# A change to a kernel

A Trainium2 kernel in raw Bass. Each change is traced through the code before it is run; then its result is given, and at the end why.

## The inputs

From the reference program:

~~~python
D_MODEL = 1024
BATCH = 1
SEQ = 512
DEPTH = 1
N_HEADS_A = D_MODEL // 128
HEAD_DIM_A = 64
A_QK_WIDTH = N_HEADS_A * 2 * HEAD_DIM_A
A_V_WIDTH = N_HEADS_A * 2 * HEAD_DIM_A
N_HEADS_B = D_MODEL // 128
DK_B = 128
DV_B = 128
B_QK_WIDTH = N_HEADS_B * DK_B
B_V_WIDTH = N_HEADS_B * DV_B
CONV_B = 4
CHUNK_B = 64
N_BRANCH = 2
D_FF = ((8 * D_MODEL // 3 + 127) // 128) * 128
CONV_FF = 3
D_PLE = 256
N_BUCKETS = 32
MAX_DISTANCE = 128
Q_BLOCK = 128
EPS = 1e-6
NEG_INF = -1e30
SPLITS = (A_QK_WIDTH, A_QK_WIDTH, A_V_WIDTH, B_QK_WIDTH, B_QK_WIDTH, B_V_WIDTH, B_V_WIDTH, N_HEADS_B, N_HEADS_B, N_BRANCH * D_MODEL)
D_IN = sum(SPLITS)
kernel_name = "hybrid_diffattn_gdn_convffn_block"
_drawn_inputs = setup_inputs
def setup_inputs(seed: int = 0) -> dict:
    key = jax.random.key(seed)
    ks = jax.random.split(key, 26)
    f32 = jnp.float32
    nrm = lambda k, shape, s: jax.random.normal(k, shape, f32) * s
    gain = lambda k, shape: 1.0 + 0.02 * jax.random.normal(k, shape, f32)
    dt = jnp.exp(jax.random.uniform(ks[10], (DEPTH, N_HEADS_B), f32, math.log(1e-3), math.log(1e-1)))
    return {
        "x": nrm(ks[0], (BATCH, SEQ, D_MODEL), 1.0),
        "p": nrm(ks[1], (DEPTH, BATCH, SEQ, D_PLE), 1.0),
        "w_in": nrm(ks[2], (DEPTH, D_MODEL, D_IN), D_MODEL ** -0.5),
        "attn_norm": gain(ks[3], (DEPTH, D_MODEL)),
        "qnorm_a": gain(ks[4], (DEPTH, HEAD_DIM_A)),
        "knorm_a": gain(ks[5], (DEPTH, HEAD_DIM_A)),
        "lam_a": nrm(ks[6], (DEPTH, 4, HEAD_DIM_A), 0.1),
        "subln_a": gain(ks[7], (DEPTH, 2 * HEAD_DIM_A)),
        "rel_bias": nrm(ks[8], (N_BUCKETS, N_HEADS_A), 0.3),
        "conv_b": nrm(ks[9], (DEPTH, CONV_B, 2 * B_QK_WIDTH + B_V_WIDTH), CONV_B ** -0.5),
        "a_log_b": jnp.log(jax.random.uniform(ks[11], (DEPTH, N_HEADS_B), f32, 1.0, 16.0)),
        "dt_bias_b": dt + jnp.log(-jnp.expm1(-dt)),
        "onorm_b": gain(ks[12], (DEPTH, DV_B)),
        "w_br_a": nrm(ks[13], (DEPTH, A_V_WIDTH, D_MODEL), A_V_WIDTH ** -0.5),
        "w_br_b": nrm(ks[14], (DEPTH, B_V_WIDTH, D_MODEL), B_V_WIDTH ** -0.5),
        "w_out": nrm(ks[15], (DEPTH, D_MODEL, D_MODEL), D_MODEL ** -0.5),
        "ffn_norm": gain(ks[16], (DEPTH, D_MODEL)),
        "w_up": nrm(ks[17], (DEPTH, D_MODEL, 2 * D_FF), D_MODEL ** -0.5),
        "conv_ff": nrm(ks[18], (DEPTH, CONV_FF, 2 * D_FF), CONV_FF ** -0.5),
        "conv_ff_bias": nrm(ks[19], (DEPTH, 2 * D_FF), 0.01),
        "w_down": nrm(ks[20], (DEPTH, D_FF, D_MODEL), D_FF ** -0.5),
        "ple_norm": gain(ks[21], (DEPTH, D_MODEL)),
        "w_ple_gate": nrm(ks[22], (DEPTH, D_MODEL, D_MODEL), D_MODEL ** -0.5),
        "w_ple_proj": nrm(ks[23], (DEPTH, D_PLE, D_MODEL), D_PLE ** -0.5),
    }
def setup_inputs(seed=0):
    import zlib
    import numpy as np
    out = dict(_drawn_inputs(seed))
    spreads = {}
    factors = {'attn_norm': 3.555,
     'qnorm_a': 7.974,
     'knorm_a': 6.906,
     'subln_a': 52.531,
     'onorm_b': 42.52,
     'ffn_norm': 12.279,
     'conv_ff_bias': 24.311,
     'ple_norm': 200.0,
     'rel_bias': 4.738,
     'p': 8.0,
     'w_ple_gate': 8.0,
     'w_ple_proj': 8.0}
    for name, (base, spread) in spreads.items():
        noise = np.random.default_rng([zlib.crc32(name.encode()), seed]).standard_normal(out[name].shape)
        drawn = base * np.exp(spread * noise) if base else spread * noise
        out[name] = __import__('jax').numpy.asarray(drawn.astype(out[name].dtype))
    for name, factor in factors.items():
        out[name] = (out[name] * factor).astype(out[name].dtype)
    return out
~~~

## The kernel

This version passes the check below. Parts that the changes do not touch are left out, as marked.

~~~python
import math
from contextlib import ExitStack
import numpy as np
import concourse.bass as bass
from concourse import mybir
F32 = mybir.dt.float32
F32R = mybir.dt.float32r
ALU = mybir.AluOpType
ACT = mybir.ActivationFunctionType
AX_X = mybir.AxisListType.X
P = 128
T = 512
NT = T // P
D = 1024
KD = D // P
H = 8
# ... lines 17 to 21 left out
PLE = 256
KP = PLE // P
# ... lines 24 to 26 left out
COLS = {"qa": 0, "ka": D, "va": 2 * D, "qb": 3 * D, "kb": 4 * D, "vb": 5 * D, "zb": 6 * D,
# ... lines 28 to 31 left out
PA_ATTN, PA_FFN, PA_PLE, PA_CONV, PA_QN, PA_KN, PA_SUB, PA_ON = 0, 8, 16, 24, 120, 121, 122, 123
# ... lines 33 to 59 left out
        self.number = number
        self.slot = slot
        self.arrival = arrival
        self.bank = bank
        self.uses = uses
class Segment:
    def __init__(self, stream, turns, slots, banks):
        self.first, self.turns, self.slots, self.banks = stream.count, turns, slots, banks
        self.slot0, self.bank0 = dict(stream.slot), dict(stream.bank)
        stream.count += turns * len(slots)
        for s in slots:
            stream.slot[s] = stream.slot.get(s, 0) + turns
        for b in banks:
            stream.bank[b] = stream.bank.get(b, 0) + turns
    def at(self, n, turn=0):
        turn, n = turn + n // len(self.slots), n % len(self.slots)
        s, b = self.slots[n], self.banks[n]
        return Chunk(turn * len(self.slots) + (self.first + n), s,
                     turn * self.slots.count(s) + (self.slot0.get(s, 0) + self.slots[:n].count(s) + 1),
                     b, turn * self.banks.count(b) + (self.bank0.get(b, 0) + self.banks[:n].count(b)))
# ... lines 80 to 84 left out
class Stream:
    def __init__(self):
        self.count, self.slot, self.bank = 0, {}, {3: 1}
        self.ba = Segment(self, 1, [0], [0])
        self.first = Segment(self, 1, [1, 2, 3], [1, 0, 2])
        self.lead = Segment(self, 1, [0, 1, 2, 3, 0, 1], [1, 0, 2, 1, 2, 0])
        self.heads = Segment(self, H - 2, [2, 3, 0, 1, 2, 0, 1], [1, 0, 2, 1, 0, 2, 1])
# ... lines 92 to 98 stand in the diff
        for name, n in FFN_ORDER:
            if name == "up":
# ... lines 101 to 108 left out
def build(nc, x, p, w_in, attn_norm, qnorm_a, knorm_a, lam_a, subln_a, rel_bias, conv_b, a_log_b,
          dt_bias_b, onorm_b, w_br_a, w_br_b, w_out, ffn_norm, w_up, conv_ff, conv_ff_bias, w_down,
          ple_norm, w_ple_gate, w_ple_proj, consts, out):
    stream = Stream()
    ctx = ExitStack()
    with ctx:
        def sb(name, shape, dt=F32, stack=ctx):
            return stack.enter_context(nc.sbuf_tensor(name, shape, dt))
        sems = {}
        def sem(name):
            if name not in sems:
                sems[name] = ctx.enter_context(nc.semaphore(name))
            return sems[name]
# ... lines 122 to 124 left out
        hn_hi = sb("hn_hi", [P, KD, T], F32R)
        hn_lo = sb("hn_lo", [P, KD, T], F32R)
        sq = sb("sq", [P, C_HOT * P])
        pt = sb("pt", [P, 3 * P])
        sm = sb("sm", [P, 64])
        def const(n):
            return sq[:, n * P:(n + 1) * P]
        ident, flip, cum, half, ones, mask = map(const, range(6))
        room = ExitStack()
        mx_hi = sb("mx_hi", [P, KD, T], F32R, room)
        mx_lo = sb("mx_lo", [P, KD, T], F32R, room)
# ... lines 136 to 142 left out
        o_a = sb("o_a", [P, H, T])
# ... lines 144 to 154 stand in the diff
        prow = sb("prow", [P, 3, P], F32, first)
# ... lines 156 to 166 left out
        qb, kb, vb, zb = (sb(n, [P, T], F32, ws) for n in ("qb", "kb", "vb", "zb"))
# ... lines 168 to 180 left out
        ws = ExitStack()
        oa_hi, oa_lo, ob_hi, ob_lo = (
            sb(n, [P, H, T], F32R, ws) for n in ("oa_hi", "oa_lo", "ob_hi", "ob_lo"))
        x_back = sb("x_back", [P, NT, D], F32, ws)
        sg = [sb(f"sg{n}", [P, T], F32, ws) for n in range(2)]
        ws.close()
        ws = ExitStack()
# ... lines 188 to 197 left out
        yT = [sb(f"yT{n}", [P, T], F32, late) for n in range(2)]
        late.close()
        ws.close()
        bank = [ctx.enter_context(nc.psum_tensor(f"bank{b}", [P, T], F32)) for b in range(8)]
        def tiles(b):
            return bank[b][:, :].rearrange("p (t c) -> p t c", c=P)
        dram_line = nc.dram_tensor("bias_line", (H, LINE), F32, kind="Internal").ap()
        w_in0, w_up0, w_down0, gate0, proj0 = w_in[0], w_up[0], w_down[0], w_ple_gate[0], w_ple_proj[0]
        bra0, brb0, wout0 = w_br_a[0], w_br_b[0], w_out[0]
# ... lines 207 to 214 left out
        def dyn(t, i):
            return t[:, bass.ds(i, 1), :].rearrange("p a t -> p (a t)")
# ... lines 217 to 219 left out
        high_ready, low_ready, product_ready = sem("w_high"), sem("w_low"), sem("product")
        bank_free = [sem(f"bank_read{b}") for b in range(4)]
        block = ctx.enter_context(nc.Block())
        @block.sync
        def _(sp):
            def load(c, w, col0, k=KD, row0=0):
                if not isinstance(c.number, int):
                    split = sp.to_reg(c.number - 2)
                    sp.wait_ge(sem("consts_in"), 16)
                    sp.wait_ge(low_ready, split)
                elif c.number > 2:
                    sp.wait_ge(low_ready, c.number - 2)
                src = w[row0:row0 + k * P, bass.ds(col0, P)].rearrange("(k p) n -> p k n", p=P)
                sp.dma_start(raw[c.slot][:, 0:k, :], src).then_inc(arrived[c.slot], 16)
            for t in range(NT):
                sp.dma_start(x_tok[:, t, :], x[0, t * P:(t + 1) * P, :]).then_inc(sem(f"x_in{t}"), 16)
                if t == 0:
                    sp.dma_start(sq[:, :], consts[:, 0:C_HOT * P]).then_inc(sem("consts_in"), 16)
# ... lines 238 to 248 left out
            for plane, row, src in rows:
                sp.dma_start(prow[row:row + src.shape[0], plane, :], src).then_inc(sem("params_in"), 16)
            for half_ in range(2):
                for row, src in ((PA_QN, qnorm_a), (PA_KN, knorm_a)):
                    sp.dma_start(prow[row:row + 1, 0, half_ * 64:half_ * 64 + 64], src).then_inc(sem("params_in"), 16)
            sp.dma_start(hot[:, :], consts[0:33, C_HOT * P:]).then_inc(sem("small_in"), 16)
            sp.dma_start(tab[0:32, :], rel_bias).then_inc(sem("small_in"), 16)
            sp.dma_start(lamr[:, :, :], lam_a[0].partition_broadcast(P)).then_inc(sem("small_in"), 16)
            sp.dma_start(alog[:, :], a_log_b[0].partition_broadcast(P)).then_inc(sem("small_in"), 16)
            sp.dma_start(dtb[:, :], dt_bias_b[0].partition_broadcast(P)).then_inc(sem("small_in"), 16)
# ... lines 259 to 263 left out
            sp.wait_ge(sem("line_ready"), 1)
            sp.dma_start(dram_line, line[:, :]).then_inc(sem("line_out"), 16)
            sp.wait_ge(sem("line_out"), 16)
            skew = bass.AP(tensor=dram_line.tensor, offset=0, ap=[[1, P], [LINE, H], [1, 256]])
            sp.dma_start(slope[:, :, :], skew).then_inc(sem("slope_in"), 16)
            for n, name in enumerate(LEAD[3:]):
                load(stream.lead.at(3 + n), w_in0, COLS[name] + (AHEAD[name] - 1) * P)
            with sp.Fori(0, H - 2) as h:
                for n, name in enumerate(TURN):
                    load(stream.heads.at(n, h), w_in0, h * P + (COLS[name] + AHEAD[name] * P))
# ... lines 274 to 284 stand in the diff
            with sp.Fori(0, KD // 4) as n:
                for q in range(4):
                    load(stream.out.at(q, n), wout0, n * (4 * P) + q * P)
            for name, part in FFN_ORDER:
                if name == "up":
# ... lines 290 to 293 left out
                    if part == 0:
                        sp.wait_ge(product_ready, stream.up[0].first)
                        sp.dma_start(p_tok[:, :, :], p[0, 0].rearrange("(t q) c -> q t c", q=P)).then_inc(sem("p_in"), 16)
# ... lines 297 to 308 left out
            with sp.Fori(0, KD) as n:
                sp.wait_ge(sem("y_ready"), n + 1)
                sp.dma_start(out[0, :, bass.ds(n * P, P)].rearrange("(t p) c -> p t c", p=P),
                             y_tok[:, :, bass.ds(n * P, P)]).then_inc(sem("stored"), 16)
            sp.wait_ge(sem("stored"), 16 * KD)
        @block.gpsimd
        def _(pool):
            def split(c, k=KD):
                pool.wait_ge(high_ready, c.number + 1)
                pool.tensor_tensor(wlo[c.slot][:, 0:k, :], raw[c.slot][:, 0:k, :],
                                   whi[c.slot][:, 0:k, :].bitcast(F32), ALU.subtract).then_inc(low_ready, 1)
            def both(c):
                if isinstance(c.number, int):
                    come, multiplied = c.arrival * 16, c.number - 2
                else:
                    come, multiplied = pool.to_reg(c.arrival * 16), pool.to_reg(c.number - 2)
                    pool.wait_ge(sem("consts_in"), 16)
                pool.wait_ge(arrived[c.slot], come)
                pool.wait_ge(product_ready, multiplied)
                pool.tensor_copy(whi[c.slot][:, :, :], raw[c.slot][:, :, :]).then_inc(high_ready, 1)
                split(c)
# ... lines 330 to 333 left out
            with pool.Fori(0, H - 2) as h:
                for n in range(7):
                    both(stream.heads.at(n, h))
# ... lines 337 to 349 stand in the diff
                else:
                    segments.append((stream.down[part], [FFN_PARTS[part]] * 4))
            segments.append((stream.ple, [KD, KP] * 2))
            for seg, ks in segments:
                with pool.Fori(0, seg.turns) as n:
                    for q in range(4):
                        split(seg.at(q, n), ks[q])
        @block.tensor
# ... lines 358 to 369 stand in the diff
                                       start=(i == 0 and n == 0), stop=last)
                    if i < k - 1:
                        yield
                if more is not None:
                    mm = more(acc)
                mm.then_inc(product_ready, 1)
                yield
            def run(*gens):
                for g in gens:
                    for _ in g:
                        pass
            class Fill:
                def __init__(self, *gens):
                    self.gens = list(gens)
                def step(self, n=1):
                    for _ in range(n):
                        while self.gens:
                            try:
                                next(self.gens[0])
                                break
                            except StopIteration:
                                self.gens.pop(0)
# ... lines 392 to 400 left out
            pe.transpose(bank[7][:, 2 * P:2 * P + 88], prow[0:88, 2, :], ident[0:88, 0:88]).then_inc(sem("params_T"), 1)
            pe.matmul(bank[6][0:H, 0:LINE], tab[:, :], hot[:, :], start=True, stop=True).then_inc(sem("line_mm"), 1)
# ... lines 403 to 430 left out
            def qk_sum(h, n, c):
                pe.wait_ge(sem("a_sq"), h * 2 + (n + 1))
                pe.matmul(bank[c.bank][:, :], half, sqr[n][:, :], start=True, stop=True).then_inc(sem("a_sum"), 1)
            def v_turn(h):
                pe.wait_ge(sem("va_raw"), h + 1)
                pe.wait_ge(sem("oa_done"), h + 1)
# ... lines 437 to 441 left out
            pe.wait_ge(sem("bias_ready"), H // 2)
            def scores(h, i):
                if i == 0:
                    pe.wait_ge(sem("qka_ready"), h * 2 + 3)
                    if not isinstance(h, int) or h > 0:
                        pe.wait_ge(sem("b_r"), h * 2)
# ... lines 448 to 466 left out
            def b_sum(h, n):
# ... lines 468 to 479 stand in the diff
                    for t in range(NT):
# ... lines 481 to 487 left out
                    pe.wait_ge(sem("ob_done"), h + 1)
# ... lines 489 to 495 stand in the diff
                if delta:
# ... lines 497 to 500 left out
                if attention:
# ... lines 502 to 517 stand in the diff
                        pe.wait_ge(sem("xi"), h * 5 + n)
# ... lines 519 to 527 stand in the diff
                        if n < 5:
                            for t in range(NT):
                                mm = pe.matmul(tiles(5)[:, t, :], xt[:, t, :], ui[:, t, :], start=True, stop=True)
                            mm.then_inc(sem("level_v"), 1)
# ... lines 532 to 538 stand in the diff
                        scores(a, n // 2 + 1)
                    if n == 2 and more_a:
                        qk_sum(h + 2, 1, at("ka"))
                if delta:
                    pe.wait_ge(sem("xt"), h * 6 + 6)
                    for t in range(NT):
                        mm = pe.matmul(tiles(5)[:, t, :], kbe[:, t, :], xt[:, t, :], start=True, stop=True)
                    mm.then_inc(sem("w_mm"), 1)
# ... lines 547 to 553 stand in the diff
                for c in range(NC):
                    t, r = c // 2, slice(64 * (c % 2), 64 * (c % 2) + 64)
                    cs = slice(c * CH, (c + 1) * CH)
                    if delta:
# ... lines 558 to 560 left out
                        pe.matmul(bank[5][r, 0:P], wt_[:, t, r], state[:, :], start=True, stop=True).then_inc(sem("ws"), 1)
# ... lines 562 to 584 left out
                    mm.then_inc(sem("g_rows"), 1)
                    b_sum(a, 1)
# ... lines 587 to 593 stand in the diff
                return lambda name: seg.at(names.index(name), h)
            turn(-1, place(stream.lead, LEAD), fill_of(stream.lead, LEAD), delta=False)
# ... lines 596 to 613 stand in the diff
                pe.matmul(bank[4][:, :], ones, (sqn, (s0, tn))[stage][c % 2][:, :], start=(c == 0),
                          stop=(c == KD - 1)).then_inc(sem("n_sum"), 1)
# ... lines 616 to 627 left out
            for name, part in FFN_ORDER:
                first_k, k = 8 * FFN_HALF[part], FFN_PARTS[part]
                if name == "up":
# ... lines 631 to 633 left out
                    if part == 0:
                        pe.wait_ge(sem("p_in"), 16)
                        for c in range(KP):
# ... lines 637 to 643 stand in the diff
                        with pe.Fori(0, KD // 4) as n:
                            for q in range(4):
                                run(gemm(stream.down[part].at(q, n), fa_hi, fa_lo, k, first_k))
                    else:
                        for n in range(KD):
                            run(gemm(stream.down[part].at(n), fa_hi, fa_lo, k, first_k))
                            if n > 0:
# ... lines 651 to 656 stand in the diff
                    mm = pe.transpose(tiles(5)[:, t, :], yT[q][:, t * P:(t + 1) * P], ident)
# ... lines 658 to 670 left out
        def _(act):
            for name in ("a_exp",):
                act.sem_inc(sem(name), 1)
            def done(ins, name, value):
                ins.then_inc(sem(name) if isinstance(name, str) else name, 1)
                act.wait_ge(sem(name) if isinstance(name, str) else name, value)
# ... lines 677 to 679 left out
            def high(c):
                act.wait_ge(arrived[c.slot], c.arrival * 16)
                if not isinstance(c.number, int) or c.number > 2:
                    act.wait_ge(product_ready, c.number - 2)
                done(nc.scalar.activation(whi[c.slot][:, :, :], raw[c.slot][:, :, :], ACT.Copy), high_ready, c.number + 1)
# ... lines 685 to 696 left out
            for c in range(KD):
                act.wait_ge(sem("x_T"), c + 1)
                done(nc.scalar.activation(hn_hi[:, c, :], bank[3 + c % 2][:, :], ACT.Copy,
                                          scale=pt[:, PA_ATTN + c:PA_ATTN + c + 1]), "h_high", c + 1)
            def prep_qk(h, n, c):
                dst = (qa_raw, ka_raw)[n]
                act.wait_ge(product_ready, c.number + 1)
                act.wait_ge(sem("qka_ready"), h * 2 + 1)
# ... lines 705 to 711 left out
            def prep_v(h, c):
                act.wait_ge(product_ready, c.number + 1)
                done(nc.scalar.activation(va_raw[:, :], bank[c.bank][:, :], ACT.Copy), bank_free[c.bank], c.uses + 1)
                act.sem_inc(sem("va_raw"), 1)
# ... lines 716 to 739 left out
            def softmax(h, i):
# ... lines 741 to 743 left out
                for j in range(2):
                    done(nc.scalar.activation(pr[j][:, 0:w], bank[3 + j][:, 0:w], ACT.Exp,
                                              bias=ast[:, 2 + j:3 + j], accum_out=ast[:, 4 + j:5 + j]),
                         "a_exp", h * 8 + (2 * i + j + 1) + 1)
            def keep_w(h, i):
                act.wait_ge(sem("a_turned"), h * 4 + (i + 1) + 1)
                done(nc.scalar.activation(wT[:, 0:i + 1, i * P:(i + 1) * P], tiles(3)[:, 0:i + 1, :], ACT.Copy),
                     "a_wT", h * 4 + (i + 1))
# ... lines 752 to 762 left out
            def turn(h, at, delta=True, attention=True, more_a=True):
                a = h + 1
# ... lines 765 to 770 stand in the diff
                    prep_qk(h + 2, 0, at("qa"))
                if attention:
# ... lines 773 to 779 left out
                for n in range(1, 6):
                    if delta:
                        act.wait_ge(sem("level_u"), h * 5 + n)
# ... lines 783 to 789 stand in the diff
                            act.wait_ge(sem("vb_ready"), h + 1)
                            act.wait_ge(sem("ob_done"), h + 1)
                            done(nc.scalar.activation(zb[:, :], bank[c.bank][:, :], ACT.Copy), "zb_raw", h + 1)
# ... lines 793 to 800 stand in the diff
                        if more_a:
                            prep_r(h + 2, 1, at("ka"))
                    if n == 4 and attention:
# ... lines 804 to 812 stand in the diff
                    act.wait_ge(sem("a_out"), a + 1)
# ... lines 814 to 828 left out
                if more_a:
                    prep_v(h + 2, at("va"))
# ... lines 831 to 836 stand in the diff
            def place(seg, names, h=0):
                return lambda name: seg.at(names.index(name), h)
            turn(-1, place(stream.lead, LEAD), delta=False)
            with act.Fori(0, H - 2) as h:
                turn(h, place(stream.heads, TURN, h))
# ... lines 842 to 859 stand in the diff
                src = bank[c.bank][:, :]
                done(nc.scalar.activation(x1[:, n, :], src, ACT.Copy), "x1_ready", n + 1)
# ... lines 862 to 865 left out
                if n == 0:
                    act.wait_ge(product_ready, stream.out.first)
                done(nc.scalar.activation(sqn[n % 2][:, :], src, ACT.Square), bank_free[c.bank], c.uses + 1)
                act.sem_inc(sem("n_sq"), 1)
# ... lines 870 to 874 left out
            for name, part in FFN_ORDER:
                if name == "up":
                    seg = stream.up[part]
# ... lines 878 to 902 left out
                ple_turn(n, 4)
# ... lines 904 to 911 stand in the diff
                ins.then_inc(sem(name) if isinstance(name, str) else name, 1)
                dve.wait_ge(sem(name) if isinstance(name, str) else name, value)
            def link(ins):
                links[2] += 1
                ins.then_inc(sem("vector_step"), 1)
                dve.wait_ge(sem("vector_step"), links[0] + links[2])
            def section():
                links[0], links[2] = links[0] + links[2], 0
            def loop(turns, body):
                section()
                base = links[0]
                per = count_links(body)
                with dve.Fori(0, turns) as i:
                    links[0], links[2] = i * per + base, 0
                    body(i)
                assert links[2] == per, (links, per)
                links[0], links[2] = base + per * turns, 0
# ... lines 929 to 956 left out
            dve.wait_ge(product_ready, c.number + 1)
            link(V.tensor_copy(ba_sb[:, :], bank[c.bank][0:16, :]))
            done(V.tensor_copy(ba_sb[:, 0:1], ba_sb[:, 0:1]), "ba_copied", 1)
            dve.sem_inc(bank_free[c.bank], 1)
# ... lines 961 to 1009 left out
            def conv(h, n, c):
# ... lines 1011 to 1020 left out
                def end():
                    done(V.scalar_tensor_tensor(out=y[:, 3:], in0=src[:, 0:T - 3], scalar=tap(0),
                                                in1=y[:, 3:], op0=ALU.mult, op1=ALU.add), bank_free[c.bank], c.uses + 1)
                    dve.sem_inc(sem("b_conv"), 1)
# ... lines 1025 to 1032 left out
            def steps(*lists):
# ... lines 1034 to 1042 left out
            def head_start(h):
                for n, scale in ((0, P ** -0.5), (1, 1.0)):
                    dve.wait_ge(sem("b_r"), h * 2 + (n + 1))
# ... lines 1046 to 1049 left out
                for t in range(NT):
                    ins = V.scalar_tensor_tensor(out=dec[:, t, :], in0=tiles(7)[:, t, :],
# ... lines 1052 to 1055 left out
                    else:
                        done(ins, "g_rows_read", h + 1)
                        dve.sem_inc(sem("dec_arg"), 1)
            def turn(h, at, vb_at, delta=True, attention=True, more_a=True):
# ... lines 1060 to 1072 left out
                if delta:
                    done(V.tensor_tensor(xt[:, :, :], ident.unsqueeze(1).to_broadcast([P, NT, P]), ct[0][:, :, :],
                                         ALU.subtract), "xt", h * 6 + 1)
                    make_ct(h, 1)
# ... lines 1077 to 1082 stand in the diff
                if attention:
                    maxima(a, 1)
                if delta:
# ... lines 1086 to 1089 left out
                    dve.wait_ge(sem("vb_T"), h + 1)
# ... lines 1091 to 1096 left out
                for n in range(1, 6):
# ... lines 1098 to 1109 left out
                    if n == 4 and delta:
                        dve.wait_ge(sem("b_sigmoid"), h * 4 + 4)
# ... lines 1112 to 1117 stand in the diff
                if delta:
# ... lines 1119 to 1121 left out
                for c in range(NC):
                    t, r = c // 2, slice(64 * (c % 2), 64 * (c % 2) + 64)
                    if delta:
                        dve.wait_ge(sem("ws"), h * 8 + (c + 1))
# ... lines 1126 to 1128 left out
                    if delta:
                        dve.wait_ge(sem("kv"), h * 8 + (c + 1))
                        last = 64 * (c % 2) + 63
# ... lines 1132 to 1148 left out
                if attention:
                    head_start(a)
# ... lines 1151 to 1156 stand in the diff
                         "g_cols", h * 2 + (n + 1))
                return [lambda: one(0, gcol, G_CUM), lambda: one(1, bcol, G_BETA)]
# ... lines 1159 to 1167 left out
            LINKS = {head_turn: 48}
# ... lines 1169 to 1189 stand in the diff
                                            in1=hn_hi[:, c, :].bitcast(F32), op0=ALU.mult, op1=ALU.subtract),
# ... lines 1191 to 1194 left out
            def up_turn(part):
                def body(n):
                    for pair in range(2):
                        f = n * 2 + (FFN_FIRST[part] + pair)
                        for q, u in ((0, u0), (1, u1)):
# ... lines 1200 to 1203 left out
                            dve.wait_ge(product_ready, c.number + 1)
# ... lines 1205 to 1209 left out
                            if q == 0:
                                dve.sem_inc(sem("u_conv"), 1)
# ... lines 1212 to 1221 left out
            for name, part in FFN_ORDER:
                if name == "up":
                    if part == 2:
                        dve.wait_ge(product_ready, stream.up[2].first)
# ... lines 1226 to 1231 left out
                else:
                    def down_turn(n, part=part, downs=downs):
                        for q in range(4):
                            c = stream.down[part].at(q, n)
                            dve.wait_ge(product_ready, c.number + 1)
                            k = n * 4 + q
                            link(V.tensor_tensor(dyn(x1, k), dyn(x1, k), bank[c.bank][:, :], ALU.add))
                            dve.sem_inc(bank_free[c.bank], 1)
                            dve.sem_inc(sem("x2_done"), 1)
# ... lines 1241 to 1243 left out
                    else:
                        for k in range(KD):
                            c = stream.down[part].at(k)
                            dve.wait_ge(product_ready, c.number + 1)
# ... lines 1248 to 1267 left out
                dve.wait_ge(sem("gate"), k + 1)
                dve.wait_ge(product_ready, c.number + 1)
                done(V.tensor_tensor(y[:, :], yg[:, :], bank[c.bank][:, :], ALU.mult), bank_free[c.bank], c.uses + 1)
                done(V.tensor_tensor(y[:, :], y[:, :], dyn(x1, k), ALU.add), "yT", k + 2)
# ... lines 1272 to 1298 left out
~~~

## The check

Each version is built for the chip and then run in the instruction-level simulator with its race detector on. The run must end, and the outputs must be finite and agree with the reference within bounds. A version can fail by a data race, a semaphore race, a deadlock, NaN or inf, wrong values, a read of memory that it has not written, or a refusal by the build. The simulator fills memory that was never written with NaN and refuses most reads of bytes that still belong to an earlier tile.

## Change 1, to the kernel above

~~~diff
--- before.py
+++ after.py
@@ -92,7 +92,8 @@
         self.late = Segment(self, 1, [2, 3, 0, 1], [0, 1, 2, 0])
         self.last = Segment(self, 1, [2], [2])
         slots, four = [3, 0, 1, 2], [0, 1, 2, 3]
-        self.mix = Segment(self, KD, slots, four)
+        self.mix_a = Segment(self, KD // 2, slots, four)
+        self.mix_b = Segment(self, KD // 2, slots, four)
         self.out = Segment(self, KD // 4, slots, four)
         self.up = [None] * 3
         self.down = [None] * 3
@@ -144,11 +145,11 @@
         o_b = sb("o_b", [P, H, T])
         ws = ExitStack()
         bias = sb("bias", [P, H, 256], F32, ws)
-        gates = sb("gates", [P, 12, NT, H], F32, ws)
         qa_raw, ka_raw, va_raw, qa, ka, va = (
             sb(n, [P, T], F32, ws) for n in ("qa_raw", "ka_raw", "va_raw", "qa", "ka", "va"))
         pr = [sb(f"pr{j}", [P, T], F32, ws) for j in range(2)]
         wT = sb("wT", [P, NT, T], F32, ws)
+        gates = sb("gates", [P, 12, NT, H], F32, ws)
         sqr = [sb(f"sqr{n}", [P, T], F32, ws) for n in range(2)]
         first = ExitStack()
         x_tok = sb("x_tok", [P, NT, D], F32, first)
@@ -274,11 +275,12 @@
             for n, name in enumerate(LATE):
                 load(stream.late.at(n), w_in0, COLS[name] + (H - 2 + AHEAD[name]) * P)
             load(stream.last.at(0), w_in0, COLS["zb"] + (H - 1) * P)
-            with sp.Fori(0, KD) as n:
-                load(stream.mix.at(0, n), w_in0, n * P + COLS["g0"])
-                load(stream.mix.at(1, n), w_in0, n * P + COLS["g1"])
-                load(stream.mix.at(2, n), bra0, n * P)
-                load(stream.mix.at(3, n), brb0, n * P)
+            for seg, gate, branch in ((stream.mix_a, COLS["g0"], bra0), (stream.mix_b, COLS["g1"], brb0)):
+                with sp.Fori(0, KD // 2) as n:
+                    for q in range(2):
+                        load(seg.at(q, n), w_in0, n * (2 * P) + (gate + q * P))
+                    for q in range(2):
+                        load(seg.at(2 + q, n), branch, n * (2 * P) + q * P)
             sp.wait_ge(sem("ob_done"), H + 1)
             for t in range(NT):
                 sp.dma_start(x_back[:, t, :], x[0, t * P:(t + 1) * P, :]).then_inc(sem("x_back_in"), 16)
@@ -337,13 +339,12 @@
             for n in range(4):
                 both(stream.late.at(n))
             both(stream.last.at(0))
-            for n in range(3):
-                both(stream.mix.at(n))
-            split(stream.mix.at(3))
-            with pool.Fori(1, KD) as n:
-                for q in range(4):
-                    split(stream.mix.at(q, n))
-            segments = [(stream.out, [KD] * 4)]
+            for n in range(8 + 3):
+                both(stream.mix_a.at(n))
+            split(stream.mix_a.at(8 + 3))
+            for n in range(12, 16):
+                split(stream.mix_a.at(n))
+            segments = [(stream.mix_b, [KD] * 4), (stream.out, [KD] * 4)]
             for name, part in FFN_ORDER:
                 if name == "up":
                     segments.append((stream.up[part], [KD] * 4))
@@ -358,12 +359,14 @@
         def _(pe):
             for name in ("a_turned", "a_scores",):
                 pe.sem_inc(sem(name), 1)
-            def gemm(c, x_hi, x_lo, k=KD, x0=0, more=None, signal=True):
+            def gemm(c, x_hi, x_lo, k=KD, x0=0, more=None, ready=None):
                 pe.wait_ge(low_ready, c.number + 1)
                 if not isinstance(c.uses, int) or c.uses > 0:
                     pe.wait_ge(bank_free[c.bank], c.uses)
                 acc = bank[c.bank][:, :]
                 for i in range(k):
+                    if ready is not None:
+                        pe.wait_ge(sem("o_split"), ready + i + 1)
                     for n, (w, xx) in enumerate(((whi, x_hi), (whi, x_lo), (wlo, x_hi))):
                         last = i == k - 1 and n == 2
                         mm = pe.matmul(acc, w[c.slot][:, i, :], xx[:, x0 + i, :],
@@ -468,12 +471,12 @@
                 pe.wait_ge(sem("b_sq"), h * 2 + (n + 1))
                 pe.wait_ge(sem("oa_done"), h + 2)
                 pe.matmul(bank[3 + n][:, :], ones, sqb[n][:, :], start=True, stop=True).then_inc(sem("b_sum"), 1)
-            def turn(h, at, fill, delta=True, attention=True, more_a=True):
+            def turn(h, at, fill, delta=True, attention=True, more_a=True, steps=(4, 6, 5, 2, 2, 2)):
                 a = h + 1
                 f = Fill(*fill)
                 if attention:
                     scores(a, 0)
-                f.step(F_[0])
+                f.step(steps[0])
                 if delta:
                     pe.wait_ge(sem("qkb_ready"), h * 2 + 2)
                     pe.wait_ge(sem("g_rows_read"), h + 1)
@@ -489,7 +492,7 @@
                     for t in range(NT):
                         mm = pe.transpose(tiles(5)[:, t, :], bcol[:, t, :], ident)
                     mm.then_inc(sem("b_rows"), 1)
-                f.step(F_[1])
+                f.step(steps[1])
                 if attention:
                     turn_w(a, 0)
                 f.step(1)
@@ -502,16 +505,12 @@
                     scores(a, 1)
                 if more_a:
                     qk_sum(h + 2, 0, at("qa"))
-                f.step(F_[2])
+                f.step(steps[2])
                 if delta:
                     pe.wait_ge(sem("qk_read"), h + 1)
                     for t in range(NT):
                         mm = pe.transpose(tiles(6)[:, t, :], kb[:, t * P:(t + 1) * P], ident)
                     mm.then_inc(sem("kb_T"), 1)
-                    pe.wait_ge(sem("vb_ready"), h + 1)
-                    for t in range(NT):
-                        mm = pe.transpose(tiles(5)[:, t, :], vb[:, t * P:(t + 1) * P], ident)
-                    mm.then_inc(sem("vb_T"), 1)
                 for n in range(1, 6):
                     if delta:
                         pe.wait_ge(sem("ct"), h * 6 + (n + 1))
@@ -519,9 +518,13 @@
                         for t in range(NT):
                             mm = pe.matmul(tiles(7)[:, t, :], ct[n % 2][:, t, :], xi[:, t, :], start=True, stop=True)
                         mm.then_inc(sem("level_u"), 1)
-                    f.step(F_[3])
+                    f.step(steps[3])
                     if delta:
                         if n == 1:
+                            pe.wait_ge(sem("vb_ready"), h + 1)
+                            for t in range(NT):
+                                mm = pe.transpose(tiles(5)[:, t, :], vb[:, t * P:(t + 1) * P], ident)
+                            mm.then_inc(sem("vb_T"), 1)
                             pe.wait_ge(sem("turned_read"), h + 1)
                         pe.wait_ge(sem("ui"), h * 5 + n)
                         pe.wait_ge(sem("xt"), h * 6 + n)
@@ -532,7 +535,7 @@
                         for t in range(NT):
                             mm = pe.matmul(tiles(6)[:, t, :], ui[:, t, :], xt[:, t, :], start=True, stop=True)
                         mm.then_inc(sem("level_vt"), 1)
-                    f.step(F_[4])
+                    f.step(steps[4])
                     if n in (2, 4) and attention:
                         turn_w(a, n // 2)
                         f.step(1)
@@ -547,7 +550,7 @@
                     for t in range(NT):
                         mm = pe.matmul(tiles(7)[:, t, :], xt[:, t, :], vbt[:, t, :], start=True, stop=True)
                     mm.then_inc(sem("u_mm"), 1)
-                f.step(F_[5])
+                f.step(steps[5])
                 if attention:
                     turn_w(a, 3)
                     v_turn(a)
@@ -587,7 +590,6 @@
                 if delta:
                     pe.wait_ge(sem("ob_sq"), h + 1)
                     pe.matmul(bank[5][:, :], ones, sqo[:, :], start=True, stop=True).then_inc(sem("ob_sum"), 1)
-            F_ = (4, 6, 5, 2, 2, 2)
             def fill_of(seg, names, h=0):
                 return [gemm(seg.at(n, h), hn_hi, hn_lo) for n in range(len(names))]
             def place(seg, names, h=0):
@@ -596,18 +598,24 @@
             with pe.Fori(0, H - 2) as h:
                 turn(h, place(stream.heads, TURN, h), fill_of(stream.heads, TURN, h))
             turn(H - 2, place(stream.late, LATE), fill_of(stream.late, LATE), more_a=False)
-            turn(H - 1, None, [gemm(c, hn_hi, hn_lo) for c in (stream.last.at(0), stream.mix.at(0), stream.mix.at(1))],
-                 attention=False, more_a=False)
-            pe.wait_ge(sem("o_split"), 1)
-            run(gemm(stream.mix.at(2), oa_hi, oa_lo))
-            pe.wait_ge(sem("o_split"), 2)
-            run(gemm(stream.mix.at(3), ob_hi, ob_lo))
-            with pe.Fori(1, KD) as n:
-                run(gemm(stream.mix.at(0, n), hn_hi, hn_lo))
-                run(gemm(stream.mix.at(1, n), hn_hi, hn_lo))
-                run(gemm(stream.mix.at(2, n), oa_hi, oa_lo))
-                run(gemm(stream.mix.at(3, n), ob_hi, ob_lo))
-            pe.wait_ge(sem("mix_sum"), KD + 1)
+            pe.wait_ge(sem("b_r"), H * 2)
+            fill = [gemm(stream.last.at(0), hn_hi, hn_lo)]
+            for n in range(2):
+                fill += [gemm(stream.mix_a.at(q, n), hn_hi, hn_lo) for q in range(2)]
+                fill += [gemm(stream.mix_a.at(2 + q, n), oa_hi, oa_lo, ready=0 if n + q == 0 else None)
+                         for q in range(2)]
+            turn(H - 1, None, fill, attention=False, more_a=False, steps=(4, 8, 6, 3, 3, 4))
+            def mix(seg, n, hi, lo, ready=None):
+                for q in range(2):
+                    run(gemm(seg.at(q, n), hn_hi, hn_lo))
+                for q in range(2):
+                    run(gemm(seg.at(2 + q, n), hi, lo, ready=ready if q == 0 else None))
+            with pe.Fori(2, KD // 2) as n:
+                mix(stream.mix_a, n, oa_hi, oa_lo)
+            mix(stream.mix_b, 0, ob_hi, ob_lo, ready=H)
+            with pe.Fori(1, KD // 2) as n:
+                mix(stream.mix_b, n, ob_hi, ob_lo)
+            pe.wait_ge(sem("gb_used"), KD + 2)
             pe.wait_ge(sem("x_back_in"), 16 * NT)
             def norm_sum(stage, c):
                 pe.wait_ge(sem("n_sq"), stage * KD + c + 1)
@@ -637,7 +645,6 @@
                             for t in range(NT):
                                 mm = pe.transpose(tiles(5 + c)[:, t, :], p_tok[:, t, c * P:(c + 1) * P], ident)
                             mm.then_inc(sem("p_T"), 1)
-                        pe.wait_ge(sem("p_split"), KP)
                 else:
                     pe.wait_ge(sem("fa_lo"), FFN_FIRST[part] + k)
                     if part < 2:
@@ -651,6 +658,7 @@
                                 norm_sum(1, n - 1)
             norm_sum(1, KD - 1)
             pe.wait_ge(sem("n_split"), 2 * KD)
+            pe.wait_ge(sem("p_split"), KP)
             def turn_y(c, q):
                 pe.wait_ge(sem("yT"), c + 2)
                 for t in range(NT):
@@ -765,6 +773,10 @@
                 if delta:
                     act.wait_ge(sem("dec_arg"), h + 1)
                     done(nc.scalar.activation(dec[:, :, :], dec[:, :, :], ACT.Exp), "dec", h + 1)
+                if not attention:
+                    act.wait_ge(sem("oa_done"), H + 1)
+                    for k in range(H):
+                        done(nc.scalar.activation(oa_hi[:, k, :], o_a[:, k, :], ACT.Copy), "o_high", k + 1)
                 if attention:
                     softmax(a, 0)
                 if more_a:
@@ -783,7 +795,9 @@
                         done(nc.scalar.activation(ui[:, :, :], tiles(7), ACT.Copy), "ui", h * 5 + n)
                     if n == 1 and more_a:
                         prep_qk(h + 2, 1, at("ka"))
-                    if n == 2:
+                    if n == 2 and attention:
+                        keep_w(a, 1)
+                    if n == (2 if attention else 1):
                         if delta:
                             c = at("zb")
                             act.wait_ge(product_ready, c.number + 1)
@@ -793,8 +807,6 @@
                             done(nc.scalar.activation(silu[:, :], bank[c.bank][:, :], ACT.Exp, scale=-1.0),
                                  bank_free[c.bank], c.uses + 1)
                             finish_sigmoid(h, 3)
-                        if attention:
-                            keep_w(a, 1)
                     if n == 3:
                         if attention:
                             softmax(a, 2)
@@ -804,9 +816,14 @@
                         keep_w(a, 2)
                     if n == 5 and attention:
                         softmax(a, 3)
+                    if n in (1, 3) and not attention:
+                        gate_a(n // 2)
                 if delta:
                     act.wait_ge(sem("w_mm"), h + 1)
                     done(nc.scalar.activation(wt_[:, :, :], tiles(5), ACT.Copy), "w_copied", h + 1)
+                if not attention:
+                    gate_a(2)
+                    gate_a(3)
                 if attention:
                     keep_w(a, 3)
                     v_copy(a)
@@ -831,6 +848,14 @@
                 if delta:
                     act.wait_ge(sem("ob_sum"), h + 1)
                     rsqrt(sqo[:, :], bank[5][:, :], 1.0 / P, ("ob_sum_read", "ob_r"), h + 1)
+            def gate_a(n):
+                c, g = stream.mix_a.at(n % 2, n // 2), sqr[n % 2][:, :]
+                act.wait_ge(product_ready, c.number + 1)
+                if n >= 2:
+                    act.wait_ge(sem("ga_used"), n - 1)
+                done(nc.scalar.activation(g, bank[c.bank][:, :], ACT.Exp, scale=-1.0), bank_free[c.bank], c.uses + 1)
+                done(nc.scalar.activation(g, g, ACT.Ln, bias=sm[:, 29:30]), "ga_log", n + 1)
+                done(nc.scalar.activation(g, g, ACT.Exp, scale=-1.0), "ga_made", n + 1)
             def b_r(h, n):
                 act.wait_ge(sem("b_sum"), h * 2 + (n + 1))
                 rsqrt(sqb[n][:, :], bank[3 + n][:, :], 1.0, ("b_ln", "b_r"), h * 2 + (n + 1))
@@ -842,18 +867,24 @@
             turn(H - 2, place(stream.late, LATE), more_a=False)
             turn(H - 1, place(stream.last, LAST), attention=False, more_a=False)
             act.wait_ge(sem("ob_done"), H + 1)
-            done(nc.scalar.activation(oa_hi[:, :, :], o_a[:, :, :], ACT.Copy), "o_high", 1)
-            done(nc.scalar.activation(ob_hi[:, :, :], o_b[:, :, :], ACT.Copy), "o_high", 2)
-            act.wait_ge(low_ready, stream.mix.at(3).number)
-            with act.Fori(0, KD) as n:
+            for k in range(H):
+                done(nc.scalar.activation(ob_hi[:, k, :], o_b[:, k, :], ACT.Copy), "o_high", H + k + 1)
+            act.wait_ge(low_ready, stream.mix_a.at(3, 2).number)
+            def mix(seg, n, made, used, ahead):
                 for q in range(2):
-                    c = stream.mix.at(q, n)
+                    c = seg.at(q, n)
                     act.wait_ge(product_ready, c.number + 1)
-                    act.wait_ge(sem("mix_sum"), n + 1)
+                    act.wait_ge(sem(used), n * 2 + (q - 1 + ahead))
                     done(nc.scalar.activation(sg[q][:, :], bank[c.bank][:, :], ACT.Sigmoid), bank_free[c.bank], c.uses + 1)
-                    high(stream.mix.at(q + 3, n))
+                    act.sem_inc(sem(made), 1)
+                    high(seg.at(q + 3, n))
                 for q in range(2, 4):
-                    high(stream.mix.at(q + 3, n))
+                    high(seg.at(q + 3, n))
+            with act.Fori(2, KD // 2) as n:
+                mix(stream.mix_a, n, "ga_made", "ga_used", 0)
+            act.wait_ge(sem("ga_used"), KD)
+            with act.Fori(0, KD // 2) as n:
+                mix(stream.mix_b, n, "gb_made", "gb_used", 2)
             for n in range(KD):
                 c = stream.out.at(n % 4, n // 4)
                 act.wait_ge(product_ready, c.number + 1)
@@ -904,8 +935,9 @@
             ple_turn(KD // 2 - 1, 1)
         @block.vector
         def _(dve):
-            for name in ("ob_done", "qka_ready", "oa_done", "mix_sum", "yT",):
+            for name in ("ob_done", "qka_ready", "oa_done", "yT"):
                 dve.sem_inc(sem(name), 1)
+            dve.sem_inc(sem("gb_used"), 2)
             dve.sem_inc(bank_free[3], 1)
             links = [0, 0, 0]
             def done(ins, name, value):
@@ -1077,6 +1109,9 @@
                     dve.wait_ge(sem("qk"), h + 1)
                     done(V.tensor_tensor(flat(at_), bank[6][:, :], flat(dec), ALU.mult), "qk_read", h + 1)
                     steps(conv(h, 2, vb_at))
+                if not attention:
+                    low_a(range(4))
+                if delta:
                     dve.wait_ge(sem("c1"), h + 1)
                     done(V.tensor_tensor(xi[:, :, :], ident.unsqueeze(1).to_broadcast([P, NT, P]), tiles(7),
                                          ALU.subtract), "xi", h * 5 + 1)
@@ -1112,6 +1147,11 @@
                         link(V.tensor_tensor(zb[:, :], zb[:, :], silu[:, :], ALU.mult))
                     if n == 4 and more_a:
                         prep(h + 2, 0)
+                    if not attention:
+                        if n in (1, 2):
+                            low_a(range(2 * n + 2, 2 * n + 4))
+                        if n in (4, 5):
+                            mix_a(n - 4, stream.mix_a.at(2 + n - 4), sqr[n - 4])
                     if n == 2 and not delta:
                         for _ in range(4):
                             side.pop(0)()
@@ -1151,6 +1191,16 @@
                 if delta:
                     dve.wait_ge(sem("ob_r"), h + 1)
                     done(V.tensor_tensor(dyn(o_b, h), dyn(o_b, h), sqo[:, :], ALU.mult), "ob_done", h + 2)
+            def low_a(chunks):
+                for k in chunks:
+                    dve.wait_ge(sem("o_high"), k + 1)
+                    done(V.tensor_tensor(oa_lo[:, k, :], o_a[:, k, :], oa_hi[:, k, :].bitcast(F32), ALU.subtract),
+                         "o_split", k + 1)
+            def mix_a(n, c, gate):
+                dve.wait_ge(sem("ga_made"), n + 1)
+                dve.wait_ge(product_ready, c.number + 1)
+                done(V.tensor_tensor(dyn(o_a, n), gate[:, :], bank[c.bank][:, :], ALU.mult), bank_free[c.bank], c.uses + 1)
+                dve.sem_inc(sem("ga_used"), 1)
             def g_steps(h):
                 def one(n, dst, g):
                     done(V.tensor_scalar(dst[:, :, :], gcols(g, h).to_broadcast([P, NT, P]), 1.0, None, ALU.mult),
@@ -1169,21 +1219,29 @@
             loop(H - 2, head_turn)
             turn(H - 2, place(stream.late, LATE), stream.heads.at(TURN.index("vb"), H - 3), more_a=False)
             turn(H - 1, None, stream.late.at(3), attention=False, more_a=False)
-            for n, (hi, lo, o) in enumerate(((oa_hi, oa_lo, o_a), (ob_hi, ob_lo, o_b))):
-                dve.wait_ge(sem("o_high"), n + 1)
-                done(V.tensor_tensor(lo[:, :, :], o[:, :, :], hi[:, :, :].bitcast(F32), ALU.subtract), "o_split", n + 1)
-            def mix_turn(n):
+            mix_a(2, stream.mix_a.at(2, 1), sqr[0])
+            mix_a(3, stream.mix_a.at(3, 1), sqr[1])
+            for k in range(H):
+                dve.wait_ge(sem("o_high"), H + k + 1)
+                done(V.tensor_tensor(ob_lo[:, k, :], o_b[:, k, :], ob_hi[:, k, :].bitcast(F32), ALU.subtract),
+                     "o_split", H + k + 1)
+            def mix_a_turn(n):
                 for q in range(2):
-                    c = stream.mix.at(2 + q, n)
+                    mix_a(n * 2 + (4 + q), stream.mix_a.at(2 + q, n + 2), sg[q])
+            LINKS[mix_a_turn] = 0
+            loop(KD // 2 - 2, mix_a_turn)
+            def mix_b_turn(n):
+                for q in range(2):
+                    c, k = stream.mix_b.at(2 + q, n), n * 2 + q
+                    dve.wait_ge(sem("gb_made"), n * 2 + (q + 1))
                     dve.wait_ge(product_ready, c.number + 1)
-                    dve.wait_ge(bank_free[q], stream.mix.at(q, n).uses + 1)
                     done(V.tensor_tensor(sg[q][:, :], sg[q][:, :], bank[c.bank][:, :], ALU.mult), bank_free[c.bank], c.uses + 1)
-                link(V.tensor_tensor(sg[0][:, :], sg[0][:, :], sg[1][:, :], ALU.add))
-                link(V.tensor_scalar(dyn(mx_hi, n), sg[0][:, :], 1.0, None, ALU.mult))
-                link(V.tensor_tensor(dyn(mx_lo, n), sg[0][:, :], dyn(mx_hi, n).bitcast(F32), ALU.subtract))
-                dve.sem_inc(sem("mix_sum"), 1)
-            LINKS[mix_turn] = 3
-            loop(KD, mix_turn)
+                    link(V.tensor_tensor(sg[q][:, :], sg[q][:, :], dyn(o_a, k), ALU.add))
+                    link(V.tensor_scalar(dyn(mx_hi, k), sg[q][:, :], 1.0, None, ALU.mult))
+                    link(V.tensor_tensor(dyn(mx_lo, k), sg[q][:, :], dyn(mx_hi, k).bitcast(F32), ALU.subtract))
+                    dve.sem_inc(sem("gb_used"), 1)
+            LINKS[mix_b_turn] = 6
+            loop(KD // 2, mix_b_turn)
             def low(stage, c, gain):
                 dve.wait_ge(sem("n_high"), stage * KD + c + 1)
                 done(V.scalar_tensor_tensor(out=hn_lo[:, c, :], in0=x1[:, c, :], scalar=pt[:, gain + c:gain + c + 1],
~~~

### Trace

1. The diff in order.
 - Stream: `mix` splits into `mix_a` and `mix_b`, four turns each, slots 3,0,1,2 and banks 0,1,2,3.
 - SBUF: `gates` moves behind `wT`.
 - sync: `g0` and `bra0` feed `mix_a`; `g1` and `brb0` feed `mix_b`.
 - pool: `both` for `mix_a` 0..10, `split` for 11..15, then `mix_b`.
 - PE: `gemm` takes `ready` (waits on `o_split`); `F_` becomes `steps`; the `vb_T` transposes move into n == 1; the last turn's fill grows to 9 chunks; the final wait becomes `gb_used`; the `p_split` wait moves later.
 - ACT: `oa_hi` is written chunk by chunk inside turn H-1; zb moves to n == 1 there; `gate_a` writes `sqr`; `ob_hi` by chunks; two mix loops.
 - DVE: `gb_used` starts at 2; `low_a` and `mix_a` run inside turn H-1; `o_a` now holds gated branch A; two mix loops follow.

2. Chunk hand-over: does each chunk get one high and one low? Pool's `both` makes the high of `mix_a` 0..10. ACT's first loop trip, n = 2, calls `high(seg.at(3,2))` = 11, then 12, 13, 14. Trip n = 3 makes 15 and, through `at(4..6,3)`, the first three of `mix_b`, with the same slots 3,0,1 and the next arrivals. `mix_b` trip 0 starts at its 3, and trip 3 ends in `out` 0..2. ACT first waits `low_ready >= mix_a.at(3,2).number`, so pool's `both` work is behind it. Coverage is complete.

3. PE fill: can it block the delta chain? Each gemm takes 8 steps. After steps of 4, 8, 1 and 6 the count is 19, with `last` ending at 8, a0 at 16, a1 at 24, a2 at 32 and a3 at 40. In the level loop each n adds 6: 25, 31, 37, 43, 49. The first a2 steps are 25..28 and need `o_split` up to 4, which `low_a(range(4))` gives before `xi`. Steps 29..31 in n = 2 need up to 7; `low_a(range(4,6))` runs in DVE's n = 1, and `low_a(range(6,8))` in n = 2. The n = 2 PE steps at issue come after `level_v` and `level_vt`. DVE's n = 2 is therefore not held by them, as far as the printed lines show.

4. Banks in that fill: a4 (bank 0) begins at step 41 in n = 4 and needs `gate_a(0)`, at ACT's n = 1, whose product ended at step 16. a5 (bank 1) begins at 49 and needs `gate_a(1)`, at ACT's n = 3, product at 24. `gate_a(2)` needs a4, ending at step 48 in n = 5. `gate_a(3)` needs a5, ending at step 56; only 53 steps are taken by `f.step(steps[5])`. The remaining steps lie in left-out lines of the chunk loop or after it; whether ACT is needed there is not shown. No deadlock is established from what is printed.

5. Bank 3 carries a3 during the last turn. Was it last used by `b_sum(a, 0)`? The new `pe.wait_ge(sem("b_r"), H * 2)` stands before the fill, so ACT has read `bank[3 + n]`. The initial `bank_free[3]` increment matches `{3: 1}`. Closed.

6. SBUF reuse. `oa_hi` is now written while turn H-1 still uses other `ws` buffers. Sizes per partition of the old `ws` in order: `bias` 8*256*4 = 8192; six of 2048 = 12288 (20480); `pr` 4096 (24576); `wT` 8192 (32768); `gates` 12*4*8*4 = 1536 (32768..34304); `sqr[0]` 34304..36352; `sqr[1]` 36352..38400. The later `ws` starts with `oa_hi` 16384 and `oa_lo` 16384, covering 0..32768, then `ob_hi` 32768..49152. The left-out lines 168 to 180 should hold the close of the first `ws`; the printed order and the exact 32768 fit indicate that both start at one base. So `oa_hi` and `oa_lo` lie only on attention buffers. ACT writes `oa_hi` after `oa_done >= H + 1`, when the last head's attention output is done. That overlap looks safe, and `gates` is spared until `ob_hi`.

7. Which buffers lie under `ob_hi`? Chunk 0 of `ob_hi` is 32768..34816, chunk 1 is 34816..36864 and chunk 2 is 36864..38912. So chunks 0 and 1 cover `sqr[0]`, and chunks 1 and 2 cover `sqr[1]`. Are `sqr[0]` and `sqr[1]` dead when ACT writes `ob_hi`? ACT runs `act.wait_ge(sem("ob_done"), H + 1)` and then the copies to `ob_hi[:, k, :]`. The gates for n = 2 and 3 were put into `sqr[0]` and `sqr[1]` by `gate_a(2)` and `gate_a(3)` earlier in ACT's turn.

8. Who reads those gates, and when? In the turn, DVE runs only `mix_a(n - 4, ...)` for n = 4, 5, that is gates 0 and 1. Gates 2 and 3 are read after `turn(H - 1, ...)` returns: `mix_a(2, stream.mix_a.at(2, 1), sqr[0])` and `mix_a(3, ..., sqr[1])`. The turn's last DVE act is the multiply with `"ob_done", h + 2`, which for h = H-1 gives H + 1. So the increment that releases ACT comes before the two reads in DVE program order.

9. Does anything else hold ACT until the reads end? Reading `sqr[0]` is signalled by `ga_used` = 3 and `sqr[1]` by `ga_used` = 4. ACT's last `ga_used` wait before the `ob_hi` copies is in `gate_a(3)`, `n - 1` = 2. Its next are in `mix`, n*2 + (q - 1) = 3 and 4, after all eight `ob_hi` copies and the `low_ready` wait. `o_high` is waited on by DVE; ACT waits on it only for its own copies. The Trainium skill's architecture page says engines run in parallel and are ordered only by semaphores. Nothing orders ACT's write of 34304..34816 in chunk 0 against DVE's read of `sqr[0]`, nor chunks 1 and 2 against the reads of both buffers. DVE must in addition pass its waits for products a6 and a7.

10. Remaining places. `mix_a` overwrites `o_a[0]` only after all eight `o_split`, hence after all `o_high` reads. `sg` in the loops is written after `ob_done`. `gb_used` starts at 2, so ACT's waits n*2 + q + 1 equal 1 and 2 in the first trip and match at two per turn; the final `KD + 2` = 10 matches 2 + 8. `mix_a_turn` links 0 and `mix_b_turn` links 3*2 = 6, as declared. `vb_T` after `level_u` 1 still precedes the bank 5 `level_v`. ACT operands and DVE's single PSUM input are legal.

11. Weighing. The one firm finding is ACT's `ob_hi` writes over `sqr`, unordered with DVE's `mix_a(2)` and `mix_a(3)` reads. It exists on every schedule, since no semaphore joins the two, and a race detector would meet it before any wrong output is compared. A hidden allocation that shifts the second `ws` could void it, but the `gates` move argues against that. The forecast is a data race in SBUF.

Verdict before the run: it fails with a data race (chance of passing: 10 in 100).

### Result

The version read memory that it had not written, or went out of bounds.

~~~text
RuntimeError: Attempt to read data for sbuf tensor sqr0 (id: 46) accessed memory that's potentially conflicting with
  - ob_hi (line 117, 
~~~

## Trying a fix

Step 9 found it: the message's `sqr0`, id 46, is the buffer read by `mix_a(2)`, and `ob_hi` is its overwriter; the text is cut after "line 117". `sqr1` has the same gap. ACT needs `ga_used` at 4, DVE's fourth post, before the first `ob_hi` copy.

~~~diff
--- before.py
+++ after.py
@@ -868,4 +868,5 @@
             turn(H - 1, place(stream.last, LAST), attention=False, more_a=False)
             act.wait_ge(sem("ob_done"), H + 1)
+            act.wait_ge(sem("ga_used"), 4)
             for k in range(H):
                 done(nc.scalar.activation(ob_hi[:, k, :], o_b[:, k, :], ACT.Copy), "o_high", H + k + 1)
~~~

The fourth `ga_used` comes after DVE has read both `sqr` buffers, so no `ob_hi` byte lands early. No cycle appears: `mix_a(2)` and `mix_a(3)` need gates that ACT made inside the turn and products 6 and 7, which use only `oa_hi` and `oa_lo`. PE asks for the `ob` split only in `mix_b`. The failing run had already passed `gate_a(3)`. What remains is a later fault in the two mix loops or in left-out buffers, which seems less likely. Chance of passing: 82 in 100.

The patched version passed the check.

The pass confirms that waiting for `ga_used` at 4 orders the `ob_hi` copies behind both late gate reads and makes no deadlock; the patched version was not run on a chip. It cures the fault and keeps the change. The first copy itself needs only `ga_used` at 3, because by step 7's ranges chunk 0 touches `sqr0` alone; the count of 4 is needed from chunk 1 on. The patch gives up the overlap of those copies with `mix_a(2)` and `mix_a(3)`, also for chunks 3 to 7, which by the same ranges touch neither `sqr` buffer.

## Why change 1 failed

A tile's bytes may be handed to another tile only after its last reader, and `ob_done` does not count the two gate reads that the change put behind it. The lines that close the first `ws` are left out; the message bears out that `sqr0` and `ob_hi` share bytes, and for `sqr1` it follows from the sizes in step 6.

Before the change no mix gate lay in `sqr`: all of them went to `sg`, which has its own place behind `ob_hi`, `ob_lo` and `x_back`.

A chip would be exposed as well: DVE could multiply with parts of `ob_hi` in place of a gate.

The trace in hindsight. Steps 7 to 9 found the right pair, the missing `ga_used` order and the byte ranges, and those numbers recount correctly. The error is in step 11: "a race detector would meet it before any wrong output is compared". It assumed which checker speaks first.

The check also refuses a read of bytes that belong to another tile. After signalling `ob_done` = 9, DVE must still pass `dve.wait_ge(product_ready, c.number + 1)` in `mix_a(2)` for chunk a6. By step 4's count, a5 ends at step 56 and so a6 at 64, beyond the 53 reached by `f.step(steps[5])`; whether left-out lines finish a6 before `ob_done` = 9 is not shown. Step 9 noted this wait, but did not conclude that the write could come first and the stale read be the reported fault.

Step 4 left open whether `gate_a(3)` blocks; the pass of the patched version settles that it does not, and the check found no second fault.

To carry over. When a buffer gains a later reader, check that the engine writing a new tile over its bytes waits for that reader; where the write can land first, the stale-read refusal may be reported rather than a race.
